# A change to a kernel

A Trainium2 kernel in raw Bass. Each change is traced through the code before it is run; then its result is given, and at the end why.

## The inputs

From the reference program:

~~~python
D_MODEL = 1024
BATCH = 1
SEQ = 512
DEPTH = 2
DEC_BATCH = 8
DEC_SEQ = 1
PAST_LEN = 2048
PAGE_SIZE = 128
N_AB_LAYERS = (DEPTH + 1) // 2
N_C_LAYERS = DEPTH // 2
FOX_HEADS = 4
FOX_DIM = 128
FOX_W = FOX_HEADS * FOX_DIM
Q_BLOCK = 128
GDN_HEADS = 4
GDN_DK = 128
GDN_DV = 128
GDN_QK_W = GDN_HEADS * GDN_DK
GDN_V_W = GDN_HEADS * GDN_DV
GDN_CONV_DIM = 2 * GDN_QK_W + GDN_V_W
CONV_W = 4
GDN_CHUNK = 64
AB_SPLITS = (FOX_W, 2 * FOX_W, 3 * FOX_W, 3 * FOX_W + FOX_HEADS,
             3 * FOX_W + FOX_HEADS + GDN_CONV_DIM,
             3 * FOX_W + FOX_HEADS + GDN_CONV_DIM + GDN_V_W,
             3 * FOX_W + FOX_HEADS + GDN_CONV_DIM + GDN_V_W + GDN_HEADS)
AB_IN = 3 * FOX_W + FOX_HEADS + GDN_CONV_DIM + GDN_V_W + 2 * GDN_HEADS
AB_MIX_W = FOX_W + GDN_V_W
RET_HEADS = 8
RET_DK = 128
RET_DV = 256
RET_QK_W = RET_HEADS * RET_DK
RET_V_W = RET_HEADS * RET_DV
RET_CHUNK = 128
C_IN = 2 * RET_QK_W + 2 * RET_V_W
ROPE_BASE = 10000.0
D_FF = 2816
EPS = 1e-6
~~~

The reference program's inputs, by name, type and shape:

~~~text
x_prompt: float32 [1, 512, 1024]
x_sample: float32 [8, 1, 1024]
cache_fox_k: float32 [1, 160, 128, 4, 128]
cache_fox_v: float32 [1, 160, 128, 4, 128]
cache_fox_logf: float32 [1, 160, 128, 4]
page_table: int32 [8, 16]
state_gdn_conv: float32 [1, 8, 3, 1536]
state_gdn_S: float32 [1, 8, 4, 128, 128]
state_ret_S: float32 [1, 8, 8, 128, 256]
norm_g: float32 [2, 3, 1024]
final_norm_g: float32 [1024]
ffn_w_gu: float32 [2, 2, 1024, 5632]
ffn_w_down: float32 [2, 2, 2816, 1024]
ab_w_in: float32 [1, 1024, 3596]
ab_w_out: float32 [1, 1024, 1024]
fox_b_f: float32 [1, 4]
gdn_conv_w: float32 [1, 4, 1536]
gdn_A_log: float32 [1, 4]
gdn_dt_bias: float32 [1, 4]
gdn_norm_g: float32 [1, 128]
c_w_in: float32 [1, 1024, 6144]
c_w_out: float32 [1, 2048, 1024]
ret_norm_g: float32 [1, 2048]
~~~

## The kernel

This version passes the check below. Parts that the changes do not touch are left out, as marked.

~~~python
from contextlib import ExitStack
import numpy as np
import concourse.bass as bass
from concourse import mybir
F32 = mybir.dt.float32
F32R = mybir.dt.float32r
I32 = mybir.dt.int32
ALU = mybir.AluOpType
ACT = mybir.ActivationFunctionType
AX = mybir.AxisListType.X
P = 128
D_MODEL, D_FF = 1024, 2816
SEQ, DEC = 512, 8
TOK = SEQ + DEC
HALF = TOK // 2
KD = D_MODEL // P
KF = D_FF // P
KH = KF // 2
NBLK = SEQ // P
FOX_HEADS = GDN_HEADS = 4
RET_HEADS, RET_DV = 8, 256
N_PAGES, N_POOL = 16, 160
CONV_W, CONV_CH = 4, 12
AB_CH = 28
EPS = 1e-6
LEVELS = 7
# ... lines 27 to 30 left out
CONST_AT = {}
# ... lines 32 to 34 left out
PAR_NORM, PAR_FINAL, PAR_CONV, PAR_GDN, PAR_RET, PAR_ROWS = 0, 48, 56, 104, 105, 121
ROW_LOGF, ROW_GC, ROW_BETA, ROW_NEGC = 0, 32, 64, 96
# ... lines 37 to 41 left out
        at, n = CONST_AT[name]
# ... lines 43 to 68 left out
class Steps:
    def __init__(self, sem, names):
        self.sem, self.names, self.next = sem, names, 0
        self.opened = 0
    def done(self, instruction, name):
        assert self.names[self.next % len(self.names)] == name, (name, self.names[self.next % len(self.names)])
        self.next += 1
        instruction.then_inc(self.sem, 1)
    def value(self, name, turn=0):
        return turn * len(self.names) + (self.names.index(name) + 1) + self.opened
    def turns(self, n):
        return len(self.names) * n + self.opened
def hold(engine, sem, value, least=1):
    if not isinstance(value, int):
        engine.wait_ge(sem, least)
    engine.wait_ge(sem, value)
def await_turns(engine, steps, n):
    hold(engine, steps.sem, steps.turns(n))
def await_step(engine, steps, name, turn=0):
    hold(engine, steps.sem, steps.value(name, turn))
def trunk_program(nc, x_prompt, x_sample, cache_k, cache_v, cache_logf, page_table, state_conv, state_gdn, state_ret,
# ... lines 90 to 95 left out
    cursor = {"main": 0}
    def at(name, shape, offset, dt=F32):
        size = 4 * int(np.prod(shape[1:]))
        assert offset % 32 == 0 and offset + size <= room, (name, offset, size, room)
        return nc.alloc_sbuf_tensor_at(name, shape, dt, offset=base + offset)
    def new(name, shape, dt=F32, area="main"):
        offset = cursor[area]
        cursor[area] = offset + -(-4 * int(np.prod(shape[1:])) // 32) * 32
        return at(name, shape, offset, dt)
    with ctx:
        def sem(name):
            return ctx.enter_context(nc.semaphore(name))
        X = new("X", [P, KD, TOK])
        IDENT = new("IDENT", [P, P])
        ONES = new("ONES", [P, P])
# ... lines 111 to 113 left out
        PAR = new("PAR", [P, P])
        RSTD = new("RSTD", [P, TOK])
        SSQ = new("SSQ", [P, TOK])
# ... lines 117 to 122 stand in the diff
        TH = new("TH", [P, TOK])
        ring_at = cursor["main"]
# ... lines 125 to 142 left out
        ACC = [ctx.enter_context(nc.psum_tensor(f"ACC{i}", [P, 2, 512], F32)) for i in range(4)]
        def bank(b, n=512):
            return ACC[b // 2][:, b % 2, 0:n]
        def halves(a):
            return a.rearrange("p (n t) -> p n t", n=2)
        consts_in = sem("consts_in")
# ... lines 149 to 154 stand in the diff
        split = sem("split")
        used = sem("used")
        tile_free = sem("tile_free")
# ... lines 158 to 160 left out
        xl_ready = sem("xl_ready")
# ... lines 162 to 168 left out
        stored = sem("stored")
        stores = [0]
        unit_at, tile_at = {}, {}
# ... lines 172 to 190 left out
        AB_Q, AB_K, AB_V, AB_CONV, AB_Z = 0, 4, 8, 12, 24
        PRJ = new("PRJ", [P, AB_CH, TOK], area="proj")
        MOH = new("MOH", [P, KD, TOK], F32R, "proj")
        MOL = new("MOL", [P, KD, TOK], F32R, "proj")
        LEV = new("LEV", [P, LEVELS, P], area="ab")
        R = new("R", [P, TOK], area="ab")
# ... lines 197 to 214 left out
        STAT = new("STAT", [P, NBLK, 4], area="fp")
        SCORE_BANK = (0, 1, 7, 5)
        KTOKS = new("KTOKS", [DEC, FOX_HEADS * P], area="fp")
        VTOKS, QTOK = RSTD[0:DEC, 0:FOX_HEADS * P], TH[0:DEC, 0:FOX_HEADS * P]
# ... lines 219 to 253 left out
        v_pe = Steps(sem("v_pe"), [f"{s}{w}" for s in range(2) for w in ("raw", "folded")])
# ... lines 255 to 263 left out
        fs_dve = Steps(sem("fs_dve"), ["suf15"] + [f"suf{g}" for g in range(14, -1, -1)]
                       + ["addlater", "qk", "scale", "addcn", "sn", "mx", "mxc", "dg", "m", "sub", "subn", "dn", "den", "rinv",
                          "norm", "normn", "vn", "add", "lo"])
        AB_UNIT, AB_TILE = unit_at["ab_in"], tile_at["ab_in"]
        AB_FREE = AB_TILE + AB_CH + 1 + 4
        SCALE = float(P) ** -0.5
        GQ, GK, GV = AB_CONV, AB_CONV + 4, AB_CONV + 8
# ... lines 271 to 277 left out
        cursor["gs"] = cursor["abwork"]
        KQ = new("KQ", [P, NJ, 2], area="gs")
        KC, QKP, EGS, VN2, W1, W2 = (new(n, [P, GDN_HEADS, DEC], area="gs") for n in ("KC", "QKP", "EGS", "VN2", "W1", "W2"))
# ... lines 281 to 286 stand in the diff
        convrows_in = sem("convrows_in")
        ss_in = sem("ss_in")
        gp_pe = Steps(sem("gp_pe"), ["prev", "tails"])
# ... lines 290 to 298 stand in the diff
        gl_act = Steps(sem("gl_act"), ["kts", "vts", "gam", "eg", "kdc", "egc"] + [f"t{n}" for n in range(1, LEVELS)]
                       + ["u", "wt", "o"])
        gl_dve = Steps(sem("gl_dve"), ["xi", "xit", "dt", "gd", "gamm", "kbt", "qet", "at", "attn", "bege", "vb", "kbe", "kd"]
                       + ["ats0", "xt0", "ats1", "x0"] + [w for n in range(1, LEVELS) for w in ([f"ats{n + 1}", f"x{n}", f"xt{n}"] if n < LEVELS - 1 else [f"xt{n}"])]
                       + ["vn", "s"])
        state_clear = sem("state_clear")
# ... lines 305 to 314 stand in the diff
        RMOH = new("RMOH", [P, RCH, TOK], F32R, "ret")
        RGATE = at("RGATE", [P, RCH, TOK], cursor["ret"])
        RMOL = new("RMOL", [P, RCH, TOK], F32R, "ret")
# ... lines 318 to 342 left out
        rm_act = Steps(sem("rm_act"), ["vt0", "vt1", "o0", "o1", "tk", "sq0", "sq1", "std", "si0", "hi0", "si1", "hi1"])
        rm_dve = Steps(sem("rm_dve"), ["kd", "att", "qd", "qsd", "qkp", "vsc", "s0", "s1", "s2", "s3", "ov", "os", "c0", "c1",
# ... lines 345 to 347 left out
        rss_stored = sem("rss_stored")
        rsp_stored = sem("rsp_stored")
# ... lines 350 to 352 left out
        def ret_turns(engine, turn):
            turn(0, 0)
            with engine.Fori(0, RET_HEADS // 2 - 1) as i:
                turn(2 * i + 1, 1)
# ... lines 357 to 363 stand in the diff
        v_pool.opened, v_pe.opened = len(v_pool.names), len(v_pe.names)
        def load_keys(engine, store, slot, first, n):
            hold(engine, prod_done, n + 1)
            for g in range(KBATCH):
                page = engine.value_load(PT_SB[0:1, bass.ds(first + g, 1)], min_val=0, max_val=N_POOL - 1)
                engine.dma_start(KPAGES[store][:, slot, g, :], cache_k[0, bass.ds(page, 1)].rearrange("a t h d -> (a t) (h d)"))\
                      .then_inc(kpage_in[slot], 16)
        block = ctx.enter_context(nc.Block())
        @block.sync
        def _(sp):
            def store(to, of):
                stores[0] += 1
                sp.dma_start(to, of).then_inc(stored, 16)
            for s in (fk_stored, fv_stored, rss_stored, rsp_stored):
                sp.sem_inc(s, 16)
            def load_unit(unit, slot, nk, source):
                hold(sp, split, unit + 1)
                sp.dma_start(RAW[:, slot, 0:nk, :], source).then_inc(raw_in[slot], 16)
# ... lines 382 to 425 left out
            slot = (AB_UNIT + AB_CH) % 2
            hold(sp, split, AB_UNIT + AB_CH + 1)
            for at_col, c0, dst_sem in ((ROW_LOGF, 3 * 512, raw_in[slot]), (ROW_GC, 3588, small_in), (ROW_BETA, 3592, small_in)):
                sp.dma_start(RAW[:, slot, 0:KD, at_col:at_col + 4], abw[:, :, c0:c0 + 4]).then_inc(dst_sem, 16)
            sp.wait_ge(gate_dve.sem, gate_dve.value("rt"))
            store(fl_prompt[0, 0].rearrange("(n p) h -> p n h", p=P), RT[:, :, ROW_LOGF:ROW_LOGF + 4])
# ... lines 432 to 439 stand in the diff
            sp.dma_start(conv_sample[0][:, CONV_W - 2, :], TAILS[CONV_W - 1:, :]).then_inc(tails_stored, 16)
            sp.wait_ge(used, AB_UNIT + AB_CH + 3)
            with sp.Fori(0, FOX_HEADS) as h:
# ... lines 443 to 448 left out
                sp.dma_start(fv_prompt[0, 0].rearrange("(n p) h d -> p n h d", p=P)[:, :, bass.ds(h, 1), :]
# ... lines 450 to 456 stand in the diff
                sp.dma_start(SS[:, h * DEC:(h + 1) * DEC, :], state_gdn[0][:, h].rearrange("b k v -> k b v")).then_inc(ss_in, 16)
            with sp.Fori(0, NBLK) as c:
                for s in range(2):
                    last, turn = 1 - s, c if s == 1 else c - 1
                    for m, steps, name in ((2, v_pool, "add2"), (3, v_pe, "raw"), (s, v_pool, "add"), (last, v_pe, "folded")):
                        await_step(sp, steps, f"{last}{name}", turn)
                        for g in range(4 * m, 4 * m + 4):
# ... lines 464 to 482 stand in the diff
            load_down(2)
# ... lines 484 to 489 left out
            sp.dma_start(DECS[:, :, :], consts[:, c0:c0 + 3 * RET_HEADS].rearrange("p (a c) -> p a c", a=3)).then_inc(ret_consts_in, 16)
            cw = c_in[0].rearrange("(k p) c -> p k c", p=P)
            V0, G0 = 2 * RET_HEADS * P, 2 * RET_HEADS * P + RET_HEADS * RET_DV
            def load_turn(h, parity):
                first = ret_first(h)
# ... lines 495 to 499 left out
                if not (isinstance(h, int) and h == 0):
                    for col in ((h - 1) * RET_DV + G0, (h - 1) * RET_DV + G0 + P):
# ... lines 502 to 515 stand in the diff
            sp.wait_ge(final_copied.sem, final_copied.value("sample"))
            store(y_sample.rearrange("b o d -> (b o) d"), YTOKS[:, :])
            sp.wait_ge(stored, 16 * stores[0])
        @block.gpsimd
        def _(pool):
            def split_unit(unit, slot, nk, raw_count):
# ... lines 522 to 526 left out
                pool.tensor_tensor(WLO[:, slot, 0:nk, :], RAW[:, slot, 0:nk, :], WHI[:, slot, 0:nk, :].bitcast(F32),
                                   ALU.subtract).then_inc(split, 1)
# ... lines 529 to 542 left out
            pool.wait_ge(fs_dve.sem, fs_dve.value("norm"))
# ... lines 544 to 566 left out
            def split_turn(h, parity):
                first = ret_first(h)
# ... lines 569 to 573 left out
            split_phase("ret_out", KD, KD // 2, 4)
            split_phase("up3", KD, KF // 2, 4)
# ... lines 576 to 586 stand in the diff
                        for n in range(2):
                            ins = pe.matmul(ACC[acc][:, n, 0:HALF], w[:, slot, k, :],
                                            a[:, k0 + k, n * HALF:(n + 1) * HALF],
                                            start=first and opens, stop=final and closes)
                ins.then_inc(used, 1)
            def statistics(r):
                pe.wait_ge(ssq_ready, SSQ_STEPS * (r + 1))
                for n in range(2):
                    ins = pe.matmul(ACC[3][:, n, 0:HALF], ONES[:, :], SSQ[:, n * HALF:(n + 1) * HALF], start=True, stop=True)
# ... lines 596 to 608 stand in the diff
                        hold(pe, tile_free, t0 + 2 * i + s + 3)
# ... lines 610 to 616 stand in the diff
            pe.wait_ge(inputs_in, 7 * 16)
            pe.transpose(bank(7, PAR_ROWS), PROWS[0:PAR_ROWS, :], IDENT[0:PAR_ROWS, 0:PAR_ROWS]).then_inc(par_turned, 1)
            for d in range(KD):
                if d >= 4:
                    pe.wait_ge(tile_free, d + 1)
                elif d == 3:
                    pe.wait_ge(par_ready, 1)
                for n in range(NBLK):
# ... lines 625 to 634 stand in the diff
            def broadcast_q(b):
                hold(pe, selb_ready, b + 1)
# ... lines 637 to 642 stand in the diff
            ins.then_inc(qtok_turned, 1)
# ... lines 644 to 651 left out
            pe.wait_ge(tile_free, AB_TILE + AB_CH + 3)
            project(AB_UNIT + AB_CH, (AB_UNIT + AB_CH) % 2, KD, 0, XH, XL)
            pe.wait_ge(tile_free, AB_FREE)
# ... lines 655 to 670 left out
            for c in range(CONV_CH):
                rows = DEC * (CONV_W - 1)
# ... lines 673 to 711 left out
            pe.wait_ge(fp_dve.sem, fp_dve.value("lo", FOX_HEADS - 1))
            for h in range(FOX_HEADS):
                pe.matmul(bank(4)[:, h * DEC:(h + 1) * DEC], IDENT[:, ROW_LOGF + h:ROW_LOGF + h + 1].broadcast_to([P, P]), R[:, SEQ:TOK], start=True, stop=True)
            pe.wait_ge(fs_dve.sem, fs_dve.value("qk"))
            fs_pe.done(pe.matmul(bank(4)[:, NDH:2 * NDH], ONES[:, :], QKS[:, :, :].rearrange("p b h -> p (b h)"), start=True, stop=True), "snew")
            pe.wait_ge(fs_dve.sem, fs_dve.value("mx"))
            fs_pe.done(pe.transpose(bank(5)[0:NDH, 0:P], MX[:, :, :].rearrange("p b h -> p (b h)"), IDENT[:, :]), "turn")
            pe.wait_ge(fs_dve.sem, fs_dve.value("dg"))
            fs_pe.done(pe.matmul(bank(6, NDH), ONES[0:NDH, :], DG[:, :], start=True, stop=True), "max")
# ... lines 721 to 732 stand in the diff
                return ins
            with pe.Fori(0, NBLK) as c:
# ... lines 735 to 791 left out
            pe.wait_ge(gl_act.sem, gl_act.value("o", NBLK - 1))
            pe.wait_ge(ss_in, 16 * GDN_HEADS)
            pe.wait_ge(gs_dve.sem, gs_dve.value("qkp"))
# ... lines 795 to 802 left out
            gs_pe.done(pe.transpose(bank(2)[0:NJ, 0:P], KC[:, :, :].rearrange("p h b -> p (h b)"), IDENT[:, :]), "kt")
            pe.wait_ge(gs_dve.sem, gs_dve.value("a3"))
            gs_pe.done(pe.transpose(bank(3)[0:NJ, 0:P], VN2[:, :, :].rearrange("p h b -> p (h b)"), IDENT[:, :]), "vt")
# ... lines 806 to 833 stand in the diff
                g, o = h - 1, 1 - p
                count = [0]
# ... lines 836 to 844 left out
                def update(n):
                    if n >= 2:
                        await_step(pe, rm_dve, f"u{n - 2}", g)
                    for b in range(2):
                        ins = pe.matmul(bank(6 + n % 2)[:, b * RET_DV:(b + 1) * RET_DV], KBLK[:, (2 * n + b) % (DEC // 2), :],
                                        KVT[:, P:3 * P], start=True, stop=True)
# ... lines 851 to 856 stand in the diff
                    hold(pe, states_stepped, g + 1)
# ... lines 858 to 866 left out
                if not is_first:
                    await_step(pe, rm_dve, "att", g)
# ... lines 869 to 893 left out
                if not is_first:
# ... lines 895 to 906 left out
                    await_step(pe, rm_act, "sq1", g)
# ... lines 908 to 912 left out
                    await_step(pe, rm_dve, "kb0", g)
# ... lines 914 to 916 left out
                    await_step(pe, rm_dve, "kb1", g)
# ... lines 918 to 926 stand in the diff
            for n in range(NBLK):
# ... lines 928 to 937 left out
        def _(act):
            def norm_chunk(r, d):
# ... lines 940 to 943 left out
                act.activation(XH[:, bass.ds(d, 1), :].rearrange("p a t -> p (a t)"),
                               X[:, bass.ds(d, 1), :].rearrange("p a t -> p (a t)"), ACT.Identity,
                               scale=PAR[:, bass.ds(PAR_NORM + KD * r + d, 1)]).then_inc(xh_ready, 1)
# ... lines 947 to 957 left out
            def deviation(r):
                act.wait_ge(stat_done, r + 1)
                act.activation(halves(RSTD[:, :]), ACC[3][:, :, 0:HALF], ACT.Sqrt, bias=EPSC[:, 0:1],
                               scale=1.0 / D_MODEL).then_inc(std_ready, 1)
            def up(f, logf_count=0):
                t0 = tile_at[f"up{f}"]
# ... lines 964 to 1021 left out
            with act.Fori(0, FOX_HEADS) as h:
                def chunk(first):
                    return PRJ[:, bass.ds(h + first, 1), 0:SEQ].rearrange("p a t -> p (a t)")
                def exponent(q):
                    await_step(act, fp_dve, f"neg{q}", h)
                    fp_act.done(act.activation(PROB[:, q, 0:(q + 1) * P], bank(SCORE_BANK[q], (q + 1) * P), ACT.Exp,
                                               bias=STAT[:, q, 1:2], accum_out=STAT[:, q, 2:3]), f"exp{q}")
# ... lines 1029 to 1044 left out
                fp_act.done(act.activation(MOH[:, bass.ds(h, 1), 0:SEQ].rearrange("p a t -> p (a t)"), bank(4), ACT.Copy), "hi")
            act.wait_ge(fk_stored, 16 * FOX_HEADS + 16)
# ... lines 1047 to 1072 stand in the diff
                await_turns(act, gl_dve, c)
                gl_act.done(act.activation(KTS[:, :, :], chunk_of(GK), ACT.Copy), "kts")
                gl_act.done(act.activation(VTS[:, :, :], chunk_of(GV), ACT.Copy), "vts")
                await_step(act, gl_dve, "gd", c)
# ... lines 1077 to 1089 left out
                await_step(act, v_pe, "1folded", c)
                act.activation(OS[:, :, bass.ds(2 * c, 2)], bank(7, 2 * FOX_HEADS).rearrange("p (s h) -> p h s", s=2), ACT.Copy).then_inc(vo_copied, 1)
            act.wait_ge(fs_dve.sem, fs_dve.value("add"))
# ... lines 1093 to 1095 left out
            gs_act.done(act.activation(BEQ[:, :, :].rearrange("p n j -> p (n j)"), bank(1, 3 * NJ), ACT.Copy), "beq")
            act.wait_ge(gs_pe.sem, gs_pe.value("kt"))
            gs_act.done(act.activation(KTK[:, :], bank(2)[0:NJ, 0:P], ACT.Copy), "kt")
# ... lines 1099 to 1111 stand in the diff
            up(1)
            norm_chunks(3)
# ... lines 1114 to 1118 left out
            def ret_turn(h, p):
                first, is_first, is_last = ret_first(h), isinstance(h, int) and h == 0, isinstance(h, int) and h == RET_HEADS
# ... lines 1121 to 1125 left out
                def gate(v):
# ... lines 1127 to 1140 left out
                if not is_first:
# ... lines 1142 to 1155 left out
                    rm_act.done(act.activation(halves(TB[:, :]), ACC[2][:, :, 0:HALF], ACT.Sqrt, bias=EPSC[:, 0:1],
                                               scale=1.0 / RET_DV), "std")
# ... lines 1158 to 1173 left out
        def _(dve):
# ... lines 1175 to 1200 left out
            def reciprocal(r):
                dve.wait_ge(std_ready, r + 1)
                dve.reciprocal(RSTD[:, :], RSTD[:, :]).then_inc(rstd_ready, 1)
                dve.wait_ge(rstd_ready, r + 1)
            def up(f):
                t0, u0 = tile_at[f"up{f}"], unit_at[f"up{f}"]
                with dve.Fori(0, KF // 2) as i:
                    for s in range(2):
# ... lines 1209 to 1214 left out
                        dve.tensor_tensor(halves(TB[:, :]), ACC[2 * s + 1][:, :, 0:HALF], halves(RSTD[:, :]),
                                          ALU.mult).then_inc(tile_free, 1)
                        hold(dve, act_ready, n + 1)
                        hold(dve, tile_free, t + 6)
                        dve.tensor_tensor(TH[:, :], TA[:, :], TB[:, :], ALU.mult).then_inc(hfull_ready, 1)
                        hold(dve, hh_ready, n + 1)
                        dve.tensor_tensor(HL[:, bass.ds(2 * i + s, 1), :].rearrange("p a t -> p (a t)"), TH[:, :],
                                          HH[:, bass.ds(2 * i + s, 1), :].rearrange("p a t -> p (a t)").bitcast(F32),
                                          ALU.subtract).then_inc(h_ready, 1)
            dve.sem_inc(tile_free, 4)
            dve.sem_inc(states_stepped, 1)
            for steps in OPENED["dve"]:
                dve.sem_inc(steps.sem, 1)
            dve.memset(ONES[:, :], 1.0).then_inc(ones_set, 1)
# ... lines 1229 to 1234 stand in the diff
            dve.wait_ge(cols_clear, 3)
            dve.memset(COLS[ROW_GC:ROW_GC + 4, 2:3], -1.0).then_inc(cols_clear, 1)
# ... lines 1237 to 1241 left out
            for d in range(KD + 1):
# ... lines 1243 to 1247 left out
                dve.tensor_copy(X[:, d, 0:SEQ], ACC[d % 4][:, 0, 0:SEQ]).then_inc(x_part, 1)
# ... lines 1249 to 1397 left out
            chain(dve.tensor_tensor(DEN[:, :, :], bank(7, NDH).rearrange("p (b h) -> p b h", h=FOX_HEADS), SN[:, :, :], ALU.add), "den")
            chain(dve.reciprocal(DEN[:, :, :], DEN[:, :, :]), "rinv")
# ... lines 1400 to 1415 stand in the diff
            with dve.Fori(0, NBLK) as c:
# ... lines 1417 to 1441 left out
                gl_dve.done(dve.tensor_tensor(AT[:, :, :], heads_of(4), GAM[:, :, :], ALU.mult), "at")
# ... lines 1443 to 1483 left out
            chain(dve.tensor_tensor(OS[:, :, :], OS[:, :, :], OT[:, :, :], ALU.add), "add")
            dve.wait_ge(fs_act.sem, fs_act.value("hi"))
# ... lines 1486 to 1493 left out
            def chain_g(ins, name):
                gs_dve.done(ins, name)
                dve.wait_ge(gs_dve.sem, gs_dve.value(name))
# ... lines 1497 to 1506 left out
            chain_g(dve.tensor_tensor(W1[:, :, :], read[:, :, :, 1], EGS[:, :, :], ALU.mult), "o1")
# ... lines 1508 to 1536 stand in the diff
            up(1)
# ... lines 1538 to 1543 left out
            def ret_turn(h, p):
                first, is_first, is_last = ret_first(h), isinstance(h, int) and h == 0, isinstance(h, int) and h == RET_HEADS
                g, o = h - 1, 1 - p
                K_SCALE = float(P) ** -0.5
                def scaled(n, out):
                    hold(dve, used, RU + first + n + 3)
                    dve.tensor_tensor(halves(out), ACC[n % 2][:, :, 0:HALF], halves(RSTD[:, :]), ALU.mult).then_inc(tile_free, 1)
# ... lines 1551 to 1578 left out
                def gate(v):
# ... lines 1580 to 1607 left out
                            rm_dve.done(dve.tensor_copy(SALL[0][:, :], kv), "s0")
# ... lines 1609 to 1681 left out
~~~

## The check

Each version is built for the chip and then run in the instruction-level simulator with its race detector on. The run must end, and the outputs must be finite and agree with the reference within bounds. A version can fail by a data race, a semaphore race, a deadlock, NaN or inf, wrong values, a read of memory that it has not written, or a refusal by the build. The simulator fills memory that was never written with NaN and refuses most reads of bytes that still belong to an earlier tile. The race detector takes semaphore waits and drains, with what follows from them, as order. Queue order serves between TensorE's matmuls and transposes, except in the row-tile case below; on another engine it does not order a compute instruction's write after an earlier compute instruction's read, whatever the distance. It also counts as data races, when nothing orders them, two engines on one PSUM bank and 32-partition quadrant, reads included; two matmuls from different row tiles of one tiling mode into one bank and quadrant; and two Pool instructions in which different Q7 cores both read or both write the same 16 partitions, the cores being counted from each operand's start partition. A wait on an engine's compute instruction covers its earlier compute instructions. Most reads of SBUF or PSUM bytes last written under another tensor's name are refused, padding included.

## Change 1, to the kernel above

~~~diff
--- before.py
+++ after.py
@@ -117,6 +117,7 @@
         SQ = new("SQ", [P, TOK])
         EPSC = new("EPSC", [P, 4])
         ZERO = new("ZERO", [P, 1, 1])
+        ROWSEL = new("ROWSEL", [P, 104])
         COLS = new("COLS", [P, 4])
         TA = new("TA", [P, TOK])
         TB = new("TB", [P, TOK])
@@ -149,6 +150,7 @@
         inputs_in = sem("inputs_in")
         cols_clear = sem("cols_clear")
         ones_set = sem("ones_set")
+        rowsel_set = sem("rowsel_set")
         raw_in = [sem("raw_in0"), sem("raw_in1")]
         zero_set = sem("zero_set")
         hi_split = sem("hi_split")
@@ -281,6 +283,12 @@
         BEQ = new("BEQ", [P, 3, NJ], area="gs")
         KTK, VTK = (new(n, [NJ, P], area="gs") for n in ("KTK", "VTK"))
         VBD = new("VBD", [NJ, 2, DEC, P], area="gs")
+        ROWSEL_ONE, NORM_ROWS = 35, 64
+        SQH = at("SQH", [P, 2 * GDN_HEADS, TOK], cursor["abwork"])
+        SQO, NRM = (at(n, [P, GDN_HEADS, TOK], cursor["abwork"] + a) for n, a in (("SQO", 12 * 1024), ("NRM", 12 * 1024 + 4 * GDN_HEADS * TOK)))
+        assert cursor["gs"] <= cursor["abwork"] + 12 * 1024
+        def row_select(r):
+            return ROWSEL[:, ROWSEL_ONE - r:ROWSEL_ONE - r + NORM_ROWS]
         KDC, EGC, BEGE = (new(n, [P, GDN_HEADS], area="ab") for n in ("KDC", "EGC", "BEGE"))
         tails_stored = sem("tails_stored")
         gdn_stored = sem("gdn_stored")
@@ -290,9 +298,9 @@
         gp_act = Steps(sem("gp_act"), ["prev", "tail0", "tail1", "tail2"])
         cv_dve = Steps(sem("cv_dve"), ["z", "p3", "s0", "p2", "s1", "p1", "s2", "w3"])
         cv_act = sem("cv_act")
-        ln_act = Steps(sem("ln_act"), ["sq0", "sq1", "std0", "std1"])
-        ln_pe = Steps(sem("ln_pe"), ["sum0", "sum1"])
-        ln_dve = Steps(sem("ln_dve"), ["inv0", "mul0", "inv1", "mul1"])
+        ln_act = Steps(sem("ln_act"), ["sqq", "sqk", "stdq", "stdk"])
+        ln_pe = Steps(sem("ln_pe"), ["sum"] + [f"b{j}" for j in range(2 * GDN_HEADS)])
+        ln_dve = Steps(sem("ln_dve"), ["inv"] + [f"mul{j}" for j in range(2 * GDN_HEADS)])
         gl_pe = Steps(sem("gl_pe"), ["gcb", "bb", "ktok", "vtok", "a", "qk"]
                       + ["t0"] + [f"{w}{n}" for n in range(1, LEVELS) for w in (("t", "x", "xt") if n < LEVELS - 1 else ("t", "xt"))]
                       + ["u", "wt", "ws", "o", "s"])
@@ -305,10 +313,10 @@
         gs_pe = Steps(sem("gs_pe"), ["r", "bc", "kt", "vt"] + [f"up{h}" for h in range(GDN_HEADS)])
         gs_act = Steps(sem("gs_act"), ["egs", "beq", "kt", "vt"])
         gs_dve = Steps(sem("gs_dve"), ["kq0", "kq1", "kc", "qkp", "a1", "a2", "a3", "o1", "o2", "o3"]
-                       + [f"{w}{h}" for h in range(GDN_HEADS) for w in ("bd", "s")])
+                       + ["bd0", "bd1", "s0", "bd2", "s1", "bd3", "s2", "s3"])
         go_act = Steps(sem("go_act"), ["sq", "std", "hi"])
-        go_pe = Steps(sem("go_pe"), ["sum"])
-        go_dve = Steps(sem("go_dve"), ["inv", "norm", "gate", "lo"])
+        go_pe = Steps(sem("go_pe"), ["sum"] + [f"b{j}" for j in range(GDN_HEADS)])
+        go_dve = Steps(sem("go_dve"), ["inv"] + [f"norm{j}" for j in range(GDN_HEADS)] + ["gate", "lo"])
         FOX_PROBS = fs_dve.value("vn")
         FOX_END = fs_dve.value("lo")
         RCH = 2 * RET_HEADS
@@ -357,7 +365,7 @@
                 turn(2 * i + 2, 0)
             turn(RET_HEADS - 1, 1)
             turn(RET_HEADS, 0)
-        OPENED = {"act": (gl_act,), "dve": (gl_dve, ln_dve, go_dve)}
+        OPENED = {"act": (gl_act,), "dve": (gl_dve,)}
         for group in OPENED.values():
             for steps in group:
                 steps.opened = 1
@@ -432,8 +440,8 @@
             sp.wait_ge(gate_dve.sem, gate_dve.value("rts"))
             store(fl_sample.rearrange("a b o h -> (a b o) h"), RTS[:, ROW_LOGF:ROW_LOGF + 4])
             sp.wait_ge(fs_act.sem, fs_act.value("vtok"))
-            store(fk_sample[0].rearrange("b o h d -> (b o) (h d)"), KTOKS[:, :])
-            store(fv_sample[0].rearrange("b o h d -> (b o) (h d)"), VTOKS)
+            sp.dma_start(fk_sample[0].rearrange("b o h d -> (b o) (h d)"), KTOKS[:, :]).then_inc(tails_stored, 16)
+            sp.dma_start(fv_sample[0].rearrange("b o h d -> (b o) (h d)"), VTOKS).then_inc(tails_stored, 16)
             store(conv_sample[0][:, 0:CONV_W - 2, :], state_conv[0][:, 1:CONV_W - 1, :])
             sp.wait_ge(gp_act.sem, gp_act.value("tail2"))
             sp.dma_start(conv_prompt[0, 0], TAILS[0:CONV_W - 1, :]).then_inc(tails_stored, 16)
@@ -450,7 +458,7 @@
                              .rearrange("p n a d -> p n (a d)"), VT).then_inc(fv_stored, 16)
             sp.wait_ge(fk_stored, 16 * FOX_HEADS + 16)
             sp.wait_ge(fv_stored, 16 * FOX_HEADS + 16)
-            sp.wait_ge(tails_stored, 32)
+            sp.wait_ge(tails_stored, 64)
             sp.wait_ge(sum_done, DEC * N_PAGES // KBATCH + 1)
             sp.wait_ge(fs_dve.sem, FOX_PROBS)
             for h in range(GDN_HEADS):
@@ -464,19 +472,22 @@
                             page = sp.value_load(PT_SB[0:1, bass.ds(2 * N_PAGES * c + (N_PAGES * s + g), 1)], min_val=0, max_val=N_POOL - 1)
                             sp.dma_start(VPAGES[:, g, :], cache_v[0, bass.ds(page, 1)].rearrange("a t h d -> (a t) (h d)"))\
                               .then_inc(vpage_in[m], 16)
+            abo = ab_out[0].rearrange("(k p) c -> p k c", p=P)
+            def load_out(i):
+                for s in range(2):
+                    load_unit(unit_at["ab_out"] + 2 * i + s, (unit_at["ab_out"] + s) % 2, KD,
+                              abo[:, :, bass.ds(2 * P * i + P * s, P)])
+            sp.wait_ge(v_pe.sem, v_pe.value("1folded", NBLK - 1))
+            load_out(0)
             sp.wait_ge(gl_dve.sem, gl_dve.value("s", NBLK - 1))
             store(gs_prompt[0, 0].rearrange("h k v -> k h v"), STATE[:, :, :])
             for h in range(GDN_HEADS):
                 sp.wait_ge(gs_dve.sem, gs_dve.value(f"s{h}"))
                 store(gs_sample[0][:, h].rearrange("b k v -> k b v"), SS[:, h * DEC:(h + 1) * DEC, :])
-            gdn_stores = stores[0]
-            sp.wait_ge(stored, 16 * gdn_stores)
+            sp.wait_ge(stored, 16 * stores[0])
             sp.sem_inc(gdn_stored, 1)
-            abo = ab_out[0].rearrange("(k p) c -> p k c", p=P)
-            with sp.Fori(0, KD // 2) as i:
-                for s in range(2):
-                    load_unit(unit_at["ab_out"] + 2 * i + s, (unit_at["ab_out"] + s) % 2, KD,
-                              abo[:, :, bass.ds(2 * P * i + P * s, P)])
+            with sp.Fori(1, KD // 2) as i:
+                load_out(i)
             load_up(1)
             load_down(1)
             load_up(2)
@@ -502,14 +513,14 @@
                         load_unit(RU + first + n, (RU + n) % 2, KD, cw[:, :, bass.ds(col, P)])
                         n += 1
             ret_turns(sp, load_turn)
-            sp.wait_ge(rsp_stored, 16 * RET_HEADS + 16)
-            sp.wait_ge(rss_stored, 16 * RET_HEADS + 16)
             co = c_out[0].rearrange("(s k p) c -> p s k c", p=P, k=KD)
             with sp.Fori(0, KD // 2) as i:
                 for s in range(4):
                     load_unit(unit_at["ret_out"] + 4 * i + s, (unit_at["ret_out"] + s) % 2, KD,
                               co[:, s % 2, :, bass.ds(2 * P * i + P * (s // 2), P)])
             load_up(3)
+            sp.wait_ge(rsp_stored, 16 * RET_HEADS + 16)
+            sp.wait_ge(rss_stored, 16 * RET_HEADS + 16)
             load_down(3)
             sp.wait_ge(final_copied.sem, final_copied.value("tok3"))
             store(y_prompt[0].rearrange("(n p) d -> p n d", p=P), YTOK[:, :, :])
@@ -576,11 +587,13 @@
             split_phase("down3", KH, KD // 2, 4)
         @block.tensor
         def _(pe):
-            def project(unit, slot, nk, acc, hi, lo, k0=0, last=True, ready=None):
+            def project(unit, slot, nk, acc, hi, lo, k0=0, last=True, ready=None, late=None):
                 hold(pe, split, unit + 3)
                 for k in range(nk):
                     if ready is not None:
                         pe.wait_ge(ready[0], ready[1] + k0 + k)
+                    if late is not None and k0 + k == late[0]:
+                        pe.wait_ge(late[1], late[2])
                     first = k == 0 and k0 == 0
                     final = last and k == nk - 1
                     for w, a, opens, closes in ((WHI, hi, True, False), (WHI, lo, False, False), (WLO, hi, False, True)):
@@ -596,13 +609,18 @@
                 ins.then_inc(stat_done, 1)
             def up(f):
                 u0, t0, r = unit_at[f"up{f}"], tile_at[f"up{f}"], NORM_OF[f"up{f}"]
-                with pe.Fori(0, KF // 2) as i:
+                def two_pairs(i, first=False):
                     for s in range(4):
                         hold(pe, tile_free, t0 + 4 * i + s + 1)
-                        if s == 2:
+                        if first and s == 3:
                             pe.wait_ge(std_ready, r + 1)
                         project(u0 + 4 * i + s, (u0 + s) % 2, KD, s, XH, XL, ready=(xl_ready, KD * r + 1))
-            def down(name, hi, lo, nk, per_chunk, ready):
+                        if first and s == 0:
+                            statistics(r)
+                two_pairs(0, first=True)
+                with pe.Fori(1, KF // 2) as i:
+                    two_pairs(i)
+            def down(name, hi, lo, nk, per_chunk, ready, late=None):
                 u0, t0 = unit_at[name], tile_at[name]
                 with pe.Fori(0, KD // 2) as i:
                     for s in range(2):
@@ -610,7 +628,7 @@
                         for m in range(per_chunk):
                             n = per_chunk * s + m
                             project(u0 + 2 * per_chunk * i + n, (u0 + n) % 2, nk, s, hi, lo, k0=nk * m,
-                                    last=m == per_chunk - 1, ready=ready)
+                                    last=m == per_chunk - 1, ready=ready, late=late)
             pe.sem_inc(used, 2)
             pe.sem_inc(v_pe.sem, v_pe.opened)
             pe.wait_ge(consts_in, 64)
@@ -625,10 +643,8 @@
                     pe.transpose(ACC[d % 4][:, 0, n * P:(n + 1) * P], XTOK[:, n, d * P:(d + 1) * P], IDENT[:, :])
                 pe.transpose(ACC[d % 4][:, 1, 0:DEC], XTOKS[:, d * P:(d + 1) * P], IDENT[0:DEC, 0:DEC]).then_inc(loaded_turned, 1)
             pe.wait_ge(tile_free, KD + 4)
-            statistics(0)
             up(0)
             down("down0", HH, HL, KH, 2, (h_ready, 1))
-            statistics(1)
             def project_ab(f, s):
                 hold(pe, tile_free, AB_TILE + f + 3)
                 project(AB_UNIT + f, (AB_UNIT + s) % 2, KD, s % 2, XH, XL, ready=(xl_ready, KD + 1))
@@ -637,6 +653,8 @@
                 pe.matmul(bank(4), SELB, QTOK, start=True, stop=True).then_inc(qb_ready, 1)
             for f in range(4):
                 project_ab(f, f)
+                if f == 0:
+                    statistics(1)
             pe.wait_ge(tile_free, AB_TILE + 8)
             for h in range(FOX_HEADS):
                 ins = pe.transpose(bank(5)[0:DEC, h * P:(h + 1) * P], PRJ[:, AB_Q + h, SEQ:TOK], IDENT[:, :])
@@ -721,12 +739,24 @@
             pe.wait_ge(fs_dve.sem, fs_dve.value("dn"))
             fs_pe.done(pe.matmul(bank(7, NDH), ONES[:, :], DEN[:, :, :].rearrange("p b h -> p (b h)"), start=True, stop=True), "den")
             pe.wait_ge(fs_dve.sem, fs_dve.value("norm"))
-            with pe.Fori(0, GDN_HEADS) as h:
-                for m, tile in enumerate((SQ, SSQ)):
-                    await_step(pe, ln_act, f"sq{m}", h)
-                    for n in range(2):
-                        ins = pe.matmul(ACC[1 + m][:, n, 0:HALF], ONES[:, :], tile[:, n * HALF:(n + 1) * HALF], start=True, stop=True)
-                    ln_pe.done(ins, f"sum{m}")
+            pe.wait_ge(rowsel_set, 2)
+            for j in range(2 * GDN_HEADS):
+                r = j if j < GDN_HEADS else 32 + j - GDN_HEADS
+                pe.wait_ge(ln_act.sem, ln_act.value("sqq" if j < GDN_HEADS else "sqk"))
+                for n in range(2):
+                    ins = pe.matmul(ACC[0][0:NORM_ROWS, n, 0:HALF], row_select(r), SQH[:, j, n * HALF:(n + 1) * HALF],
+                                    start=j == 0, stop=j == 2 * GDN_HEADS - 1)
+            ln_pe.done(ins, "sum")
+            pe.wait_ge(ln_dve.sem, ln_dve.value("inv"))
+            for j in range(2 * GDN_HEADS):
+                r = j if j < GDN_HEADS else 32 + j - GDN_HEADS
+                if j >= 3:
+                    pe.wait_ge(ln_dve.sem, ln_dve.value(f"mul{j - 3}"))
+                for n in range(2):
+                    ins = pe.matmul(ACC[1 + j % 3][:, n, 0:HALF], IDENT[0:NORM_ROWS, r:r + 1].broadcast_to([NORM_ROWS, P]),
+                                    TA[0:NORM_ROWS, n * HALF:(n + 1) * HALF], start=True, stop=True)
+                ln_pe.done(ins, f"b{j}")
+            pe.wait_ge(ln_dve.sem, ln_dve.value(f"mul{2 * GDN_HEADS - 1}"))
             def per_head(b, left, right, start=True, stop=True):
                 for h in range(GDN_HEADS):
                     ins = pe.matmul(bank(b)[:, h * P:(h + 1) * P], left(h), right(h), start=start, stop=stop)
@@ -806,28 +836,37 @@
             pe.wait_ge(gs_act.sem, gs_act.value("vt"))
             for h in range(GDN_HEADS):
                 pe.wait_ge(gs_dve.sem, gs_dve.value(f"bd{h}"))
+                if h >= 2:
+                    pe.wait_ge(gs_dve.sem, gs_dve.value(f"s{h - 2}"))
                 for n in range(2):
                     ins = pe.matmul(ACC[2 + h % 2][:, n, :], KTK[:, :], VBD[:, h % 2, 4 * n:4 * n + 4, :].rearrange("j b d -> j (b d)"),
                                     start=True, stop=True)
                 gs_pe.done(ins, f"up{h}")
+            pe.wait_ge(go_act.sem, go_act.value("sq"))
+            for j in range(GDN_HEADS):
+                for n in range(2):
+                    ins = pe.matmul(ACC[0][0:NORM_ROWS, n, 0:HALF], row_select(j), SQO[:, j, n * HALF:(n + 1) * HALF],
+                                    start=j == 0, stop=j == GDN_HEADS - 1)
+            go_pe.done(ins, "sum")
             pe.wait_ge(gs_dve.sem, gs_dve.value(f"s{GDN_HEADS - 1}"))
-            with pe.Fori(0, GDN_HEADS) as h:
-                await_step(pe, go_act, "sq", h)
+            pe.wait_ge(go_dve.sem, go_dve.value("inv"))
+            for j in range(GDN_HEADS):
+                if j >= 2:
+                    pe.wait_ge(go_dve.sem, go_dve.value(f"norm{j - 2}"))
                 for n in range(2):
-                    ins = pe.matmul(ACC[0][:, n, 0:HALF], ONES[:, :], SQ[:, n * HALF:(n + 1) * HALF], start=True, stop=True)
-                go_pe.done(ins, "sum")
-            pe.wait_ge(go_dve.sem, go_dve.value("lo", GDN_HEADS - 1))
+                    ins = pe.matmul(ACC[2 + j % 2][:, n, 0:HALF], IDENT[0:NORM_ROWS, j:j + 1].broadcast_to([NORM_ROWS, P]),
+                                    TA[0:NORM_ROWS, n * HALF:(n + 1) * HALF], start=True, stop=True)
+                go_pe.done(ins, f"b{j}")
+            pe.wait_ge(fs_dve.sem, FOX_END)
             with pe.Fori(0, KD // 2) as i:
                 for s in range(2):
                     hold(pe, tile_free, tile_at["ab_out"] + 2 * i + s + 3)
-                    project(unit_at["ab_out"] + 2 * i + s, (unit_at["ab_out"] + s) % 2, KD, s, MOH, MOL)
-            statistics(2)
+                    project(unit_at["ab_out"] + 2 * i + s, (unit_at["ab_out"] + s) % 2, KD, s, MOH, MOL,
+                            late=(FOX_HEADS, go_dve.sem, go_dve.value("lo")))
             up(1)
             down("down1", HH, HL, KH, 2, (h_ready, KF + 1))
-            statistics(3)
             up(2)
             down("down2", HH, HL, KH, 2, (h_ready, 2 * KF + 1))
-            statistics(4)
             pe.wait_ge(ret_consts_in, 64)
             def ret_turn(h, p):
                 first, is_first, is_last = ret_first(h), isinstance(h, int) and h == 0, isinstance(h, int) and h == RET_HEADS
@@ -851,6 +890,8 @@
                     rm_pe.done(ins, f"r{n}")
                 if not is_last:
                     tile()
+                if is_first:
+                    statistics(4)
                 if not is_first:
                     hold(pe, tile_free, RTILE + first + 4)
                     await_step(pe, rp_dve, "k", g)
@@ -918,9 +959,7 @@
                     update(2)
                     update(3)
             ret_turns(pe, ret_turn)
-            pe.wait_ge(rm_dve.sem, rm_dve.value("lo1", RET_HEADS - 1))
-            down("ret_out", RMOH, RMOL, KD, 2, None)
-            statistics(5)
+            down("ret_out", RMOH, RMOL, KD, 2, None, late=(RCH - 2, rm_dve.sem, rm_dve.value("lo1", RET_HEADS - 1)))
             up(3)
             down("down3", HH, HL, KH, 2, (h_ready, 3 * KF + 1))
             statistics(6)
@@ -1047,26 +1086,26 @@
             act.wait_ge(fv_stored, 16 * FOX_HEADS + 16)
             def whole(chunk):
                 return PRJ[:, bass.ds(chunk, 1), :].rearrange("p a t -> p (a t)")
+            def channels(first, count):
+                return PRJ[:, first:first + count, :]
             act.wait_ge(cv_dve.sem, cv_dve.value("w3", CONV_CH - 1))
-            with act.Fori(0, CONV_CH + GDN_HEADS) as c:
-                act.activation(whole(c + AB_CONV), whole(c + AB_CONV), ACT.Silu).then_inc(cv_act, 1)
+            act.activation(channels(GQ, 2 * GDN_HEADS), channels(GQ, 2 * GDN_HEADS), ACT.Silu).then_inc(cv_act, 1)
             act.wait_ge(fs_dve.sem, fs_dve.value("sub"))
             sc = SC[:, :, :, :].rearrange("p b g h -> p (b g h)")
             fs_act.done(act.activation(sc, sc, ACT.Exp), "exp")
             act.wait_ge(fs_dve.sem, fs_dve.value("subn"))
             sn = SN[:, :, :].rearrange("p b h -> p (b h)")
             fs_act.done(act.activation(sn, sn, ACT.Exp), "expn")
-            act.wait_ge(cv_act, CONV_CH + GDN_HEADS)
-            with act.Fori(0, GDN_HEADS) as h:
-                for m, (tile, chunk) in enumerate(((SQ, GQ), (SSQ, GK))):
-                    await_turns(act, ln_dve, h)
-                    ln_act.done(act.activation(tile[:, :], whole(h + chunk), ACT.Square), f"sq{m}")
-                for m, (tile, chunk) in enumerate(((TA, GQ), (TB, GK))):
-                    await_step(act, ln_pe, f"sum{m}", h)
-                    ln_act.done(act.activation(halves(tile[:, :]), ACC[1 + m][:, :, 0:HALF], ACT.Sqrt,
-                                               bias=EPSC[:, 1 - m:2 - m], scale=float(P) if m == 0 else 1.0), f"std{m}")
-            act.wait_ge(ln_dve.sem, ln_dve.value("mul1", GDN_HEADS - 1))
-            act.wait_ge(tails_stored, 32)
+            act.wait_ge(tails_stored, 64)
+            act.wait_ge(cv_act, 1)
+            ln_act.done(act.activation(SQH[:, 0:GDN_HEADS, :], channels(GQ, GDN_HEADS), ACT.Square), "sqq")
+            ln_act.done(act.activation(SQH[:, GDN_HEADS:, :], channels(GK, GDN_HEADS), ACT.Square), "sqk")
+            act.activation(channels(GV, 2 * GDN_HEADS), channels(GV, 2 * GDN_HEADS), ACT.Silu).then_inc(cv_act, 1)
+            act.wait_ge(ln_pe.sem, ln_pe.value("sum"))
+            for rows, c, scale, name in ((slice(0, 32), 1, float(P), "stdq"), (slice(32, NORM_ROWS), 0, 1.0, "stdk")):
+                ln_act.done(act.activation(halves(TA[rows, :]), ACC[0][rows, :, 0:HALF], ACT.Sqrt, bias=EPSC[rows, c:c + 1], scale=scale), name)
+            act.wait_ge(ln_dve.sem, ln_dve.value(f"mul{2 * GDN_HEADS - 1}"))
+            act.wait_ge(tails_stored, 64)
             with act.Fori(0, NBLK) as c:
                 def chunk_of(first):
                     return PRJ[:, first:first + GDN_HEADS, bass.ds(c * P, P)]
@@ -1099,13 +1138,12 @@
             act.wait_ge(gs_pe.sem, gs_pe.value("vt"))
             gs_act.done(act.activation(VTK[:, :], bank(3)[0:NJ, 0:P], ACT.Copy), "vt")
             act.wait_ge(gs_dve.sem, gs_dve.value("o3"))
-            with act.Fori(0, GDN_HEADS) as h:
-                await_turns(act, go_dve, h)
-                go_act.done(act.activation(SQ[:, :], whole(h + GQ), ACT.Square), "sq")
-                await_step(act, go_pe, "sum", h)
-                go_act.done(act.activation(halves(TA[:, :]), ACC[0][:, :, 0:HALF], ACT.Sqrt, bias=EPSC[:, 0:1], scale=1.0 / P), "std")
-                await_step(act, go_dve, "gate", h)
-                go_act.done(act.activation(MOH[:, bass.ds(h + FOX_HEADS, 1), :].rearrange("p a t -> p (a t)"), TH[:, :], ACT.Copy), "hi")
+            go_act.done(act.activation(SQO[:, :, :], channels(GQ, GDN_HEADS), ACT.Square), "sq")
+            act.wait_ge(go_pe.sem, go_pe.value("sum"))
+            go_act.done(act.activation(halves(TA[0:NORM_ROWS, :]), ACC[0][0:NORM_ROWS, :, 0:HALF], ACT.Sqrt,
+                                       bias=EPSC[0:NORM_ROWS, 0:1], scale=1.0 / P), "std")
+            act.wait_ge(go_dve.sem, go_dve.value("gate"))
+            go_act.done(act.activation(MOH[:, FOX_HEADS:, :], NRM[:, :, :], ACT.Copy), "hi")
             act.wait_ge(gdn_stored, 1)
             norm_chunks(2)
             deviation(2)
@@ -1229,6 +1267,9 @@
             dve.memset(EPSC[:, 0:1], EPS).then_inc(ones_set, 1)
             dve.memset(EPSC[:, 1:2], P * EPS).then_inc(ones_set, 1)
             dve.memset(EPSC[:, 2:3], 1.0).then_inc(ones_set, 1)
+            dve.memset(ROWSEL[:, :], 0.0).then_inc(rowsel_set, 1)
+            dve.wait_ge(rowsel_set, 1)
+            dve.memset(ROWSEL[:, ROWSEL_ONE:ROWSEL_ONE + 1], 1.0).then_inc(rowsel_set, 1)
             dve.memset(COLS[:, 0:2], 0.0).then_inc(cols_clear, 1)
             dve.memset(COLS[:, 2:3], 1.0).then_inc(cols_clear, 1)
             dve.memset(COLS[:, 3:4], 0.0).then_inc(cols_clear, 1)
@@ -1400,16 +1441,14 @@
             chain(dve.tensor_tensor(SC[:, :, :, :], SC[:, :, :, :], over_pages(DEN), ALU.mult), "norm")
             chain(dve.tensor_tensor(SN[:, :, :], SN[:, :, :], DEN[:, :, :], ALU.mult), "normn")
             chain(dve.tensor_tensor(OT[:, :, :].rearrange("p h b -> p b h"), by_head(AB_V), SN[:, :, :], ALU.mult), "vn")
-            dve.wait_ge(cv_act, CONV_CH + GDN_HEADS)
-            with dve.Fori(0, GDN_HEADS) as h:
-                for m, (tile, chunk) in enumerate(((TA, GQ), (TB, GK))):
-                    await_step(dve, ln_act, f"std{m}", h)
-                    ln_dve.done(dve.reciprocal(tile[:, :], tile[:, :]), f"inv{m}")
-                    await_step(dve, ln_dve, f"inv{m}", h)
-                    x = PRJ[:, bass.ds(h + chunk, 1), :].rearrange("p a t -> p (a t)")
-                    ln_dve.done(dve.tensor_tensor(x, x, tile[:, :], ALU.mult), f"mul{m}")
-            dve.wait_ge(tails_stored, 32)
-            dve.wait_ge(ln_dve.sem, ln_dve.value("mul1", GDN_HEADS - 1))
+            dve.wait_ge(ln_act.sem, ln_act.value("stdk"))
+            ln_dve.done(dve.reciprocal(TA[0:NORM_ROWS, :], TA[0:NORM_ROWS, :]), "inv")
+            for j in range(2 * GDN_HEADS):
+                dve.wait_ge(ln_pe.sem, ln_pe.value(f"b{j}"))
+                x = halves(PRJ[:, GQ + j, :])
+                ln_dve.done(dve.tensor_tensor(x, ACC[1 + j % 3][:, :, 0:HALF], x, ALU.mult), f"mul{j}")
+            dve.wait_ge(tails_stored, 64)
+            dve.wait_ge(ln_dve.sem, ln_dve.value(f"mul{2 * GDN_HEADS - 1}"))
             dve.wait_ge(lev_in, 16)
             dve.memset(STATE[:, :, :], 0.0).then_inc(state_clear, 1)
             dve.wait_ge(state_clear, 1)
@@ -1508,29 +1547,32 @@
             chain_g(dve.tensor_tensor(W2[:, :, :], VN2[:, :, :], grid(BEQ[:, 2, :]), ALU.mult), "o2")
             chain_g(dve.tensor_tensor(new_tokens(GQ), W1[:, :, :], W2[:, :, :], ALU.add), "o3")
             dve.wait_ge(gs_act.sem, gs_act.value("vt"))
-            for h in range(GDN_HEADS):
+            def own_rows(h):
                 if h >= 2:
                     dve.wait_ge(gs_pe.sem, gs_pe.value(f"up{h - 2}"))
                 gs_dve.done(dve.tensor_tensor(VBD[:, h % 2, :, :], VTK[:, None, :].broadcast_to([NJ, DEC, P]),
                                               IDENT[0:NJ, h * DEC:(h + 1) * DEC][:, :, None].broadcast_to([NJ, DEC, P]), ALU.mult), f"bd{h}")
+            own_rows(0)
+            own_rows(1)
+            for h in range(GDN_HEADS):
                 dve.wait_ge(gs_pe.sem, gs_pe.value(f"up{h}"))
                 for b in range(DEC):
                     ins = dve.scalar_tensor_tensor(out=SS[:, h * DEC + b, :], in0=SS[:, h * DEC + b, :], scalar=EGS[:, h, b:b + 1],
                                                    in1=ACC[2 + h % 2][:, b // 4, (b % 4) * P:(b % 4 + 1) * P], op0=ALU.mult, op1=ALU.add)
                 gs_dve.done(ins, f"s{h}")
-            with dve.Fori(0, GDN_HEADS) as h:
-                def whole(chunk):
-                    return PRJ[:, bass.ds(h + chunk, 1), :].rearrange("p a t -> p (a t)")
-                await_step(dve, go_act, "std", h)
-                go_dve.done(dve.reciprocal(TA[:, :], TA[:, :]), "inv")
-                await_step(dve, go_dve, "inv", h)
-                go_dve.done(dve.scalar_tensor_tensor(out=TB[:, :], in0=whole(GQ), scalar=PAR[:, PAR_GDN:PAR_GDN + 1], in1=TA[:, :],
-                                                     op0=ALU.mult, op1=ALU.mult), "norm")
-                await_step(dve, go_dve, "norm", h)
-                go_dve.done(dve.tensor_tensor(TH[:, :], TB[:, :], whole(AB_Z), ALU.mult), "gate")
-                await_step(dve, go_act, "hi", h)
-                go_dve.done(dve.tensor_tensor(MOL[:, bass.ds(h + FOX_HEADS, 1), :].rearrange("p a t -> p (a t)"), TH[:, :],
-                                              MOH[:, bass.ds(h + FOX_HEADS, 1), :].rearrange("p a t -> p (a t)").bitcast(F32), ALU.subtract), "lo")
+                if h + 2 < GDN_HEADS:
+                    own_rows(h + 2)
+            dve.wait_ge(go_act.sem, go_act.value("std"))
+            go_dve.done(dve.reciprocal(TA[0:NORM_ROWS, :], TA[0:NORM_ROWS, :]), "inv")
+            for j in range(GDN_HEADS):
+                dve.wait_ge(go_pe.sem, go_pe.value(f"b{j}"))
+                go_dve.done(dve.scalar_tensor_tensor(out=halves(NRM[:, j, :]), in0=ACC[2 + j % 2][:, :, 0:HALF], scalar=PAR[:, PAR_GDN:PAR_GDN + 1],
+                                                     in1=halves(PRJ[:, GQ + j, :]), op0=ALU.mult, op1=ALU.mult), f"norm{j}")
+            dve.wait_ge(go_dve.sem, go_dve.value(f"norm{GDN_HEADS - 1}"))
+            dve.wait_ge(cv_act, 2)
+            go_dve.done(dve.tensor_tensor(NRM[:, :, :], NRM[:, :, :], PRJ[:, AB_Z:AB_Z + GDN_HEADS, :], ALU.mult), "gate")
+            dve.wait_ge(go_act.sem, go_act.value("hi"))
+            go_dve.done(dve.tensor_tensor(MOL[:, FOX_HEADS:, :], NRM[:, :, :], MOH[:, FOX_HEADS:, :].bitcast(F32), ALU.subtract), "lo")
             dve.wait_ge(gdn_stored, 1)
             update("ab_out", 1.0, 1)
             reciprocal(2)
~~~

### Trace

1. The hunks, in order.
   - ROWSEL [P,104] is added in main (416 bytes, 13 × 32), with semaphore rowsel_set.
   - SQH, SQO and NRM are laid at abwork offsets 0, 12288 and 20608.
   - ln, gs and go step lists change. OPENED drops ln_dve and go_dve.
   - The fk_sample and fv_sample stores move to tails_stored, whose waits go from 32 to 64.
   - load_out(0) moves ahead of the GDN stores. The rsp/rss waits move behind load_up(3).
   - PE gains `late`; statistics move inside up, project_ab and ret turn 0; the ln and go sums become row-selected.
   - ACT batches Silu, Square, Sqrt and the hi copy.
   - DVE sets ROWSEL and does the ln, state and go work per step.

2. ROWSEL. The zero memset increments rowsel_set, the wait for 1 follows, and the one-column memset raises it to 2. PE waits for 2. `row_select(r)` starts at 35-r: r=0 gives columns 35..98, r=3 gives 32..95, r=35 gives 0..63. The one stands at output row r each time, and 99 ≤ 104. All 128 rows are written under that name.

3. The ln sums. For j=0..3 r is 0..3; for j=4..7 r is 32..35. Each n has its own bank of ACC[0], started at j=0 and stopped at j=7, so two groups never share a bank. On the Trainium skill's PSUM page, `first_mm` clears one bank over the written quadrants; here that is 64 rows, and the later seven matmuls accumulate. Unselected rows hold zero, so Sqrt gives sqrt(bias) and the reciprocal is finite. q rows use scale 128 with EPSC column 1, k rows scale 1 with column 0, as in the removed lines.

4. The ln broadcast. `b{j}` writes ACC[1 + j % 3]: j=0,1,2 use ACC[1..3], j=3 waits mul0, j=7 (ACC[2]) waits mul4. DVE reads one PSUM input and one SBUF input, which is legal. TA rows 0..63 are written by stdq and stdk, inverted by DVE in place, and PE waits "inv". ACC[3] now joins in: bank 7 held "den" and bank 6 "max"; PE's wait on fs_dve "norm" follows both DVE uses. After the last mul PE waits mul7 before the gl banks.

5. Does ACT's vts read PRJ GV before the second Silu lands? That Silu has no direct ACT wait. It precedes stdq and stdk in the ACT queue; DVE waits stdk, and ACT waits mul7 before gl. A wait on stdk covers earlier ACT work, so the chain orders it, for PE's reads too. Square waits cv_act 1. DVE's gate waits cv_act 2, the exact total. channels(GV, 8) covers chunks 20..27, thus V and Z.

6. tails_stored. Four DMAs now use it, 64 in all; every printed wait is for 64, so no partial count is read. `stores[0]` drops by two together with the increments on stored. The printed waits computed from it remain consistent.

7. SQH takes 8 × 520 × 4 = 16640 bytes from abwork. ACT writes it after expn, the 64 on tails_stored and cv_act 1. Could DVE still be using DEN or SN there, at "dn" to "vn"? SC is needed through the V phase while the gl tiles are live, so it does not share their bytes. The addresses of DEN, SN and DG are in left-out lines, and this question stays open. KTOKS, a visible fp tile, is covered by the 64.

8. SQO spans 12288..20607 and NRM 20608..28927; the assert keeps gs tiles below 12288. SQO is written after o3, which follows the whole gl recurrence on DVE and the gs reads of it. KTK, VTK and VBD live below 12288, so these operands of the running state update are not touched.

9. gs_dve order. DVE issues bd0, bd1, s0, bd2, s1, bd3, s2, s3, the list's order, so done() does not assert. bd2 waits up0 (VBD slot 0), PE up2 waits s0 (ACC[2]), bd3 waits up1, up3 waits s1. No cycle: up0 needs only bd0.

10. The go block. PE sums into ACC[0] after up3 and waits s3 and "inv" before b0 on ACC[2]. b2 waits norm0, b3 waits norm1. DVE writes NRM, waits norm3, gates in place; ACT copies to MOH after "gate", and DVE subtracts after "hi". Names match writers throughout. ab_out then uses ACC[0] and ACC[1]; "inv" follows std, which was ACC[0]'s last reader. Chunks 0..3 of MOL are covered by FOX_END, chunks 4..7 by `late` at k=4.

11. Opening credits. await_turns on ln_dve and go_dve is gone, and OPENED, which drives both the increments and `opened`, loses both entries. gl_dve keeps its one.

12. load_out(0). RAW is filled after v_pe "1folded" of turn 3. Does SS share RAW's bytes? SS takes 32 × 512 = 16384 bytes and is stored later. Its placement is left out; the gdn_stored wait before norm_chunks(2) fits an overlay of tiles that ACT or DVE writes later, not the ring. The order of split units is unchanged: slots 1 and 0 from load_out(0), then trips 1..3.

13. statistics inside up. For r=2, s=0 goes to ACC[0], then ACC[3] takes the sums; s=1 and 2 use ACC[1] and ACC[2]; s=3 waits std_ready 3, so deviation has read ACC[3]. ACC[3]'s former reader is norm3, before go "lo". XH comes from X times PAR without RSTD, so the first projection needs no statistics. In project_ab, f=0 uses ACC[0] and f=2 waits for a tile release that needs RSTD; statistics(1) is already issued. Ret turn 0 places statistics(4) after tile(), and turn 1's hold on tile_free comes later. No cycle is visible.

14. ret_out. `late` waits at k0+k=14 for lo1 of turn 7. Chunks 0..13 belong to heads 0..6; PE's wait on "att" of turn 7 passes every turn-6 value of rm_dve, and lo1 follows hi1. The targets ACC[0] and ACC[1] are held by tile_free.

15. rsp/rss waits. up3 now may write HH and HL before SP has seen the last state stores complete. Do the stored state tiles share bytes with HH or HL? Those allocations are left out, so no printed line shows a race. The waits still precede load_down(3), hence YTOK.

16. Weighing. No printed count, bank, name or shape fails. The riskiest new access that closes is the V read of step 5, closed by `act.wait_ge(ln_dve.sem, ln_dve.value(f"mul{2 * GDN_HEADS - 1}"))`. The remaining doubt is an overlay race, from step 15 or step 7, that left-out addresses decide. The forecast is a pass, with a data race as the alternative.

Verdict before the run: it passes the check (chance of passing: 66 in 100).

### Result

The version failed with a data race.

~~~text
PsumBankConflict: PSUM bank conflict (core 0): PE WRITE(ACC0) and the earlier DVE READ(ACC0) both use PSUM bank 0, partitions 0-31, and nothing orders them: the earlier instruction is DVE instruction #754 and engine PE is only synchronized with DVE instructions through #751.
Prior Instruction I-13531 : DVE TensorScalarPtr out=[dt.float32@X_49_set:R[DVE_tmp_13529][[4160, 128], [1, 520]]] in=[dt.float32@ACC0_set:[[1024, 128], [512, 2], [1, 260]], 1, dt.float32@X_49_set:R[DVE_tmp_13529][[4160, 128], [1, 520]]] op0=AluOpType.mult reverse0=False op1=AluOpType.add reverse1=False apply_transpose=False is_tensor_scalar_addr=False is_scalar_tensor_tensor=True is_tensor_tensor_scan=False negate_second_output=False  update:S[tile_free]++1
Current Instruction I-5526 :  PE Matmult wait:S[xl_ready]>=17 out=[dt.float32@ACC0_set:[[1024, 128], [1, 260]]] in=[dt.float32r@XH_69_set:[[4160, 128], [1, 260]], dt.float32r@WHI_67_set+1408:[[2816, 128], [1, 128]]] start_tensor_calc=True stop_tensor_calc=False tile_size=(128, 128) tile_position=(0, 0) 
~~~

## Trying a fix

The message names a PE matmul writing ACC0 and an earlier DVE read of ACC0 that updates X. Its wait xl_ready>=17 is KD*2+1, hence `up(1)`, s=0, k=0; the read is `update("ab_out", ...)`. tile_free stands at 4 plus the tiles released (DVE's `t + 6`). up's hold, `t0 + 4 * i + s + 1`, covers only tile t0-4. But ab_out alternates ACC[0] and ACC[1], so ACC[0] was last tile t0-2 and ACC[1] t0-1. The change moved `statistics(r)`, whose ssq_ready wait had covered them, behind the first projection. The first pair needs t0+3 and t0+4, which is the `+ 3` that ab_out uses. Placed in up, it also mends up2 and up3 after the two-buffer down and ret_out tiles; `project_ab` already has it.

~~~diff
--- before.py
+++ after.py
@@ -612,5 +612,5 @@
                 def two_pairs(i, first=False):
                     for s in range(4):
-                        hold(pe, tile_free, t0 + 4 * i + s + 1)
+                        hold(pe, tile_free, t0 + 4 * i + s + (3 if first and s < 2 else 1))
                         if first and s == 3:
                             pe.wait_ge(std_ready, r + 1)
~~~

The first tile now waits for t0+3, so DVE's read of ACC[0] in tile t0-2 is finished; s=1 waits for t0+4, every earlier tile. Of PE's work, those releases depend only on instructions already issued, so no cycle arises, and up0 follows a wait for KD+4. Statistics still follow the first projection. The remaining risk is a second fault that this one hid: the left-out tile() of ret turn 0, or an overlay met after the moved rsp and rss waits. Chance of passing: 77 in 100.

The patched version passed the check.

The pass bears out that up's first hold, at s=0, was too short; the patched version was not run on a chip. It cures the fault and keeps `statistics(r)` behind the first projection, giving up only that projection's overlap with tile t0-2. The s=1 term is likely redundant, since `statistics(r)` waits first; what ssq_ready covers rests on left-out lines. No run tested up2 or up3 alone. A hold before `two_pairs(0, first=True)` would also do.

## Why change 1 failed

The rule is the check's, and the Trainium skill's PSUM page gives it too: PE and DVE must not meet on one bank and quadrant, and queue order on PE says nothing about DVE. Before the change, `statistics(2)` stood between `ab_out` and `up(1)` and most likely made PE wait for the whole residual update. On a chip, a collision error or an overwritten tile could follow when DVE lags; not run.

The trace in hindsight. Step 13 went wrong. It says "For r=2, s=0 goes to ACC[0], then ACC[3] takes the sums" and then names only the former reader of ACC[3]. It took ACC[0] as free, and "the first projection needs no statistics" looked at data alone, not at the order that the removed call gave.

The printed code showed the gap: `ab_out` holds for `tile_at["ab_out"] + 2 * i + s + 3`, a distance of two tiles, and `up` for a distance of four. The last hold in `ab_out` already needs t0+2, so `up`'s first hold, for t0+1, adds nothing, and PE can pass it with tiles t0-2 and t0-1 unreleased.

Step 16's "No printed count, bank, name or shape fails" is therefore false. Step 14's "held by tile_free" for `ret_out` holds, by `down`'s `hold(pe, tile_free, t0 + 2 * i + s + 3)`. The overlays doubted in steps 7 and 15 are untouched by the repair, and the patched version has them without a report.

To carry over. When a change moves a full wait away from the boundary between a loop that rotates two PSUM accumulators and one that rotates four, recompute the second loop's first holds from each accumulator's last tile in the first loop.
